# A change to a kernel

A Trainium2 kernel in Tile. Each change is traced through the code before it is run; then its result is given, and at the end why.

## The inputs

From the reference program:

~~~python
D_MODEL = 1024
BATCH = 1
SEQ = 256
DEPTH = 1
EPS = 1e-6
HEAD_DIM = 64
ROPE_THETA = 10000.0
NSA_HEADS = 8
NSA_KV_GROUPS = 2
NSA_GROUP = NSA_HEADS // NSA_KV_GROUPS
NSA_WIDTH = NSA_HEADS * HEAD_DIM
KV_WIDTH = NSA_KV_GROUPS * HEAD_DIM
CMP_BLOCK = 32
CMP_STRIDE = 16
CMP_HIDDEN = 128
SEL_BLOCK = 64
SEL_TOPK = 16
WINDOW = 512
Q_CHUNK = 32
FORCE_BONUS = 1000.0
HGRN_HEADS = 4
HGRN_EXPAND = 128
HGRN_HEAD_V = 128
HGRN_WIDTH = HGRN_HEADS * HGRN_EXPAND
HGRN_V_WIDTH = HGRN_HEADS * HGRN_HEAD_V
HGRN_CHUNK = 32
PEER_HEADS = 8
PEER_NKEYS = 128
PEER_NEXPERTS = PEER_NKEYS * PEER_NKEYS
PEER_QDIM = 256
PEER_TOPK = 16
PEER_TOK_CHUNK = 128
IN_SPLITS = (NSA_WIDTH, KV_WIDTH, KV_WIDTH, KV_WIDTH, KV_WIDTH, KV_WIDTH, KV_WIDTH, 3 * NSA_HEADS, HGRN_WIDTH, HGRN_WIDTH, HGRN_V_WIDTH, HGRN_V_WIDTH, 2 * D_MODEL)
IN_COLS = NSA_WIDTH + 6 * KV_WIDTH + 3 * NSA_HEADS + 2 * HGRN_WIDTH + 2 * HGRN_V_WIDTH + 2 * D_MODEL
kernel_name = 'nsa_hgrn2_peer_hybrid_block'
~~~

The reference program's inputs, by name, type and shape:

~~~text
x: float32 [1, 256, 1024]
c: float32 [1, 1024]
w_ada: float32 [1, 1024, 6144]
b_ada: float32 [1, 6144]
g_mix: float32 [1, 1024]
g_ffn: float32 [1, 1024]
w_in: float32 [1, 1024, 5400]
cmp_pos_k: float32 [1, 32, 64]
cmp_pos_v: float32 [1, 32, 64]
w_ck1: float32 [1, 2048, 128]
w_ck2: float32 [1, 128, 64]
w_cv1: float32 [1, 2048, 128]
w_cv2: float32 [1, 128, 64]
hgrn_lb_logits: float32 [2, 512]
hgrn_out_norm: float32 [1, 128]
w_branch: float32 [1, 2, 512, 1024]
w_out: float32 [1, 1024, 1024]
w_peer_q: float32 [1, 1024, 2048]
peer_sub_keys: float32 [1, 2, 8, 128, 128]
peer_u: float32 [1, 16384, 1024]
peer_v: float32 [1, 16384, 1024]
g_final: float32 [1024]
~~~

## The kernel

This version passes the check below. Parts that the changes do not touch are left out, as marked.

~~~python
from contextlib import ExitStack, nullcontext
from itertools import chain
import numpy as np
import concourse.bass as bass
import concourse.tile as tile
from concourse import mybir
from concourse._compat import with_exitstack
from concourse.masks import make_identity
F32 = mybir.dt.float32
F32R = mybir.dt.float32r
BF = mybir.dt.bfloat16
F16 = mybir.dt.float16
U32 = mybir.dt.uint32
AF = mybir.ActivationFunctionType
OP = mybir.AluOpType
AX = mybir.AxisListType
P = 128
D = 1024
T = 256
ND = D // P
NT = T // P
# ... lines 22 to 27 stand in the diff
NG = 2
# ... lines 29 to 37 stand in the diff
_o = 0
for _n, _w in (("c", 8), ("b", 48), ("gm", 8), ("gf", 8), ("ng", 1), ("lb", 8), ("pk", 16), ("pv", 16),
               ("ck2", 64), ("cv2", 64)):
    _SMALL[_n] = (_o, _w)
    _o += _w
NSMALL = _o
_CONST = {}
_o = 0
for _n, _w in (("cos", 128), ("sin", 128)):
# ... lines 47 to 50 left out
def ap_of(t, offset, dims):
    return bass.AP(tensor=t.tensor, offset=t.offset + offset, ap=[list(t.ap[0])] + dims)
@with_exitstack
def hybrid_block(ctx: ExitStack, tc: tile.TileContext, A):
    nc = tc.nc
    base = ctx.enter_context(tc.tile_pool(name="base", bufs=1))
    stream = ctx.enter_context(tc.tile_pool(name="stream", bufs=4))
    psum = ctx.enter_context(tc.tile_pool(name="psum", bufs=2, space=bass.MemoryType.PSUM))
    pre = ExitStack()
    pp = pre.enter_context(tc.tile_pool(name="pre", bufs=1))
    def ahead_of(name):
        return tc.high_priority(AHEAD[name]) if name in AHEAD else nullcontext()
    def load(src):
        r = stream.tile([P, WMAX], F32, name="raw", bufs=4)
        r = r[:, :src.shape[-1]]
        nc.sync.dma_start(r, src)
        return r
    def split_into(hi, lo, src, hook=None):
        nc.scalar.copy(hi, src)
        trail = lambda: nc.vector.tensor_tensor(lo, src, hi.bitcast(F32), op=OP.subtract)
        (hook or (lambda t: t()))(trail)
    def split_raw(r, into=None, hook=None):
        n = r.shape[-1]
        if into is not None:
            split_into(into[0], into[1], r, hook)
            return into
        hi = stream.tile([P, WMAX], F32R, name="hi", tag="hl", bufs=HL)[:, :n]
        lo = stream.tile([P, WMAX], F32R, name="lo", tag="hl", bufs=HL)[:, :n]
        split_into(hi, lo, r, hook)
        return hi, lo
    def split(src):
        with ahead_of("split"):
            return split_raw(load(src))
    def mm(out, l, r, start, stop):
        nc.tensor.matmul(out, l, r, start=start, stop=stop, skip_group_check=True)
    def mm3(out, lh, ll, rh, rl, start, stop):
        mm(out, lh, rh, start, False)
        mm(out, lh, rl, False, False)
        mm(out, ll, rh, False, stop)
    def pa(name):
        return psum.tile([P, 512], F32, name=name, tag="a", bufs=2)
    def ps(name):
        return psum.tile([P, 512], F32, name=name, tag="s", bufs=2)
    def py(name):
        return psum.tile([P, 512], F32, name=name, tag="y", bufs=4)
    small = base.tile([P, NSMALL], F32, name="small")
    nc.sync.dma_start(small, A["small"])
    S = {n: small[:, o:o + w] for n, (o, w) in _SMALL.items()}
    xT = base.tile([P, ND, T], F32, name="xT")
    for b in range(2):
        nc.sync.dma_start(xT[:, 4 * b:4 * b + 4], A["x"][:, 4 * b:4 * b + 4])
    const = pp.tile([P, NCONST], F32, name="const")
    C = {n: const[:, o:o + w] for n, (o, w) in _CONST.items()}
    ident = base.tile([P, P], F32, name="ident")
    make_identity(nc, ident)
    ones = base.tile([P, P], F32, name="ones")
    nc.vector.memset(ones, 1.0)
    warm = base.tile([P, 1], F32, name="warm")
    epsc = base.tile([P, 1], F32, name="epsc")
    nc.vector.memset(epsc, EPS)
    reset = pp.tile([P, T], F32, name="reset")
# ... lines 112 to 128 stand in the diff
            ada_sum(k, j)
            yield
        nc.vector.tensor_tensor(mod[:, k], mod[:, k], S["b"][:, k * ND:(k + 1) * ND], op=OP.add)
        if k == 4:
            nc.vector.scalar_tensor_tensor(modA[:, 1], mod[:, k], 1.0, S["gf"], op0=OP.add, op1=OP.mult)
    def advance(it, n=1):
        for _ in range(n):
            next(it, None)
    def rsqrt_start(r, ms, sums, scale):
        nc.vector.tensor_scalar(ms, sums, scale, EPS, op0=OP.mult, op1=OP.add)
        nc.scalar.activation(r, sums, AF.Abs_reciprocal_sqrt, bias=epsc, scale=scale)
    def rsqrt_step(r, ms, t):
        nc.vector.tensor_tensor(t, r, r, op=OP.mult)
        nc.vector.scalar_tensor_tensor(t, t, -0.5, ms, op0=OP.mult, op1=OP.mult)
        nc.vector.scalar_tensor_tensor(r, t, 1.5, r, op0=OP.add, op1=OP.mult)
    def rsqrt_to(r, ms, t, sums, scale):
        rsqrt_start(r, ms, sums, scale)
        rsqrt_step(r, ms, t)
    def rsqrt(pool, sums, n, scale, name, tag, bufs):
        ms, r, t = (pool.tile([P, n], F32, name=name + k, tag=tag, bufs=bufs) for k in "mrt")
        rsqrt_to(r, ms, t, sums, scale)
        return r
    def preload(func, after=None):
        nc.scalar.activation(warm, ones[:, 0:1] if after is None else after, func)
    ms_ = tc.manual_schedule()
    ms_.__enter__()
    pss = ps("ssq")
    nc.scalar.activation(cs, S["c"], AF.Sigmoid)
    nc.vector.tensor_tensor(cs, cs, S["c"], op=OP.mult)
    pcr = [py("pcr").rearrange("p (j q) -> p j q", j=4) for b in range(2)]
    for dt in range(ND):
        mm(pcr[dt // 4][:, dt % 4], cs[:, dt:dt + 1].to_broadcast([P, P]), ident, True, True)
    lbt = S["lb"].rearrange("p (r h) -> p r h", r=2)
    lb = base.tile([P, 6, 4], F32, name="lbw")
    nc.vector.tensor_tensor(lb[:, 2], lbt[:, 0], lbt[:, 1], op=OP.max)
    nc.vector.tensor_tensor(lb[:, 3], lbt[:, 0], lb[:, 2], op=OP.subtract)
    nc.vector.tensor_tensor(lb[:, 4], lbt[:, 1], lb[:, 2], op=OP.subtract)
    nc.scalar.activation(lb[:, 3:5], lb[:, 3:5], AF.Exp)
    preload(AF.Abs_reciprocal_sqrt)
    for b in range(2):
        nc.scalar.copy(crow[:, 512 * b:512 * b + 512], pcr[b].rearrange("p j q -> p (j q)"))
    xr = pp.tile([P, ND, T], F32, name="xr", tag="y8", bufs=2)
    for b in range(2):
        x4 = xT[:, 4 * b:4 * b + 4]
        nc.vector.tensor_tensor(xr[:, 4 * b:4 * b + 4], x4, x4, op=OP.mult)
        nc.vector.tensor_tensor(xr[:, 4 * b:4 * b + 2], xr[:, 4 * b:4 * b + 2], xr[:, 4 * b + 2:4 * b + 4], op=OP.add)
        for dt in range(4 * b, 4 * b + 2):
            mm(pss[:, :T], ones, xr[:, dt], dt == 0, dt == 5)
    hh = base.tile([P, ND, T], F32R, name="hh", tag="H", bufs=2)
    hl = base.tile([P, ND, T], F32R, name="hlo", tag="H", bufs=2)
    bg = base.tile([P, ND], F32, name="bg")
    nc.vector.scalar_tensor_tensor(bg, S["b"][:, ND:2 * ND], 1.0, S["gm"], op0=OP.add, op1=OP.mult)
    room = [pp.tile([P, 8, 512], F32, name="wf", tag="mg"), pp.tile([P, 4, 512], F32, name="wf2", tag="y8", bufs=2)]
    room += [pp.tile([P, 2, 512], F32, name="wf3", tag="p4", bufs=3) for i in range(3)]
    room = [t[:, i] for t in room for i in range(t.shape[1])]
    of = [(pa if i < 2 else py)("col").rearrange("p (a c) -> p a c", a=2) for i in range(2 * NG)]
    def f_some(j):
        for i in range(4 * NG):
            w = room[NG * j + i // 4][:, i % 4 * P:i % 4 * P + P]
            mm(of[i // 2][:, i % 2], w, xr[:, j], j == 0 and i % 2 == 0, j == ND - 1)
    def remainder(j):
        nc.vector.tensor_tensor(hl[:, j], xr[:, j], hh[:, j].bitcast(F32), op=OP.subtract)
    for j in range(ND):
        col = slice(j, j + 1)
        ada_sum(1, j)
# ... lines 194 to 231 left out
    ada = chain(ada_col(2), ada_col(4), ada_col(3))
    def tform(w, out, rh=None, rl=None):
        wh, wl = w
        rh, rl = (hh, hl) if rh is None else (rh, rl)
        for dt in range(ND):
            c = slice(dt * P, (dt + 1) * P)
            mm(out, wh[:, c], rh[:, dt], dt == 0, False)
            mm(out, wh[:, c], rl[:, dt], False, False)
        for dt in range(ND):
            c = slice(dt * P, (dt + 1) * P)
            mm(out, wl[:, c], rh[:, dt], False, dt == ND - 1)
    def rowform(src, n=256):
# ... lines 244 to 250 left out
        for hf in range(-(-ND // m)):
            rows = range(m * hf, min(m * hf + m, ND))
            wh, wl = split(src[hf][:, :len(rows) * n])
# ... lines 254 to 310 left out
    def queries(i):
# ... lines 312 to 315 left out
        pt = ps("pqT").rearrange("p (j a t) -> p j a t", j=2, a=NT)
# ... lines 317 to 322 left out
    R = {}
    def k_transpose(rot, name):
        kT[name] = pp.tile([P, 2, T], F32, name="kT" + name)
        nc.gpsimd.memset(kT[name], 0.0)
        pt = ps("pk").rearrange("p (a t) -> p a t", a=4)
        for tt in range(NT):
# ... lines 329 to 332 left out
    def cmp_rows(dup, pos, name):
        pt = ps("pc").rearrange("p (g t) -> p g t", g=2)
# ... lines 335 to 337 left out
        r = pp.tile([P, 16, 2, 15], F32, name="R" + name, tag="t2k", bufs=T2K)
# ... lines 339 to 348 left out
        R[name] = (rh, rl)
# ... lines 350 to 355 left out
        for tt in range(NT):
# ... lines 357 to 374 left out
        for tt in range(NT):
# ... lines 376 to 386 left out
    def compress(name):
        ph = ps("ph")
        rh, rl = R[name]
        for hf in range(2):
# ... lines 391 to 403 left out
        pt = ps("pht")
# ... lines 405 to 437 left out
    def softmax_gate(pS, nh, nk, prob, g24, clamp):
        st = pp.tile([P, 4, 8], F32, name="st", bufs=4)
# ... lines 440 to 444 left out
        for h in range(nh):
            nc.scalar.activation(prob[:, h], pS[:, h], AF.Exp, bias=st[:, 1, h:h + 1], scale=0.125,
                                 accum_out=st[:, 2, h:h + 1])
# ... lines 448 to 455 left out
    def attend(tt, bi, br, g):
# ... lines 457 to 459 left out
        if tt not in pos_:
            pos_[tt] = py("po").rearrange("p (j t) -> p j t", j=4)
        po = pos_[tt]
# ... lines 463 to 473 left out
        for kb in range(tt + 1):
            pt = ps("pT").rearrange("p (h t) -> p h t", h=4)
# ... lines 476 to 481 left out
    def attend_cmp(tt):
        assert done.count(tt) == 4
        qs = slice(tt * P, (tt + 1) * P)
        po = pos_[tt]
# ... lines 486 to 492 left out
        pt = ps("pTc").rearrange("p (g t) -> p g t", g=4)
# ... lines 494 to 510 left out
        nc.scalar.activation(f, f, AF.Identity, scale=-1.0, bias=ones[:, 0:1])
# ... lines 512 to 514 left out
        nc.scalar.activation(ki, bcum, AF.Exp, scale=-1.0)
# ... lines 516 to 524 left out
    def within():
        ke, ki = rec["ke"], rec["ki"]
        rec["ker"] = ker = pp.tile([P, NT, 4, P], F32, name="ker", tag="ker")
        for tt in range(NT):
            s = slice(tt * P, (tt + 1) * P)
            pt = ps("pke").rearrange("p (h t) -> p h t", h=4)
# ... lines 531 to 552 left out
    def recur(c):
        tt, cc = c // 4, c % 4
        if cc == 0:
            rec["po"] = py("poh").rearrange("p (h t) -> p h t", h=4)
        po, eb, ker, v = rec["po"], rec["eb"], rec["ker"], hv[0]
        if cc == 0:
            for h in range(4):
                mm(po[:, h], v[:, tt, h * P:(h + 1) * P], AT[tt][:, h], h == 0, False)
        rs = slice(32 * cc, 32 * cc + 32)
        if c > 0:
            for h in range(4):
                mm(po[:, h, rs], state[0][:, h], qd[h // 2][:, h % 2, c * 32:(c + 1) * 32], False, cc == 3 and h == 3)
        if c < 7:
            pkv = py("pkv").rearrange("p (h t) -> p h t", h=4)
# ... lines 567 to 570 left out
            if c == 0:
                nc.scalar.copy(new, pkv)
            else:
                for h in range(4):
                    nc.vector.scalar_tensor_tensor(new[:, h], state[0][:, h], eb[:, h, c * 32 + 31:c * 32 + 32],
                                                   pkv[:, h], op0=OP.mult, op1=OP.add)
            state[0] = new
        if cc == 3:
            oraw[tt] = pp.tile([P, 4, P], F32, name="oraw", tag="t2b", bufs=5)
            nc.scalar.copy(oraw[tt], po)
    def recur_norm(tt):
        s = slice(tt * P, (tt + 1) * P)
        on = oraw[tt]
        sq = pp.tile([P, 512], F32, name="sqh", tag="t2k", bufs=T2K)
        nc.scalar.activation(sq, on.rearrange("p h t -> p (h t)"), AF.Square)
        pq = ps("pq")
        mm(pq, ones, sq, True, True)
# ... lines 588 to 591 left out
        split_into(ohh[:, :, s], ohl[:, :, s], on)
    count = {}
    for ch in ORDER:
        i = count.get(ch, 0)
# ... lines 596 to 603 left out
        elif ch == "a":
            advance(ada)
        elif ch == "M":
# ... lines 607 to 609 left out
        elif ch.isdigit():
# ... lines 611 to 615 left out
                    attend(j // 5, *((2, "w", 0), (2, "w", 1), (1, "s", 0), (1, "s", 1))[j % 5])
        else:
            with ahead_of(ch):
                {"f": forget, "p": lambda: rec_query(i), "g": lambda: rec_gate(i), "q": lambda: queries(0),
                 "Q": lambda: queries(1), "K": keys_cs, "W": keys_w, "V": values_cs, "h": lambda: rec_value(0),
                 "H": lambda: rec_value(1), "x": lambda: compress("k"), "X": lambda: compress("v"),
                 "c": compressed_k, "C": compressed_v, "d": decays, "e": within, "r": lambda: recur(i)}[ch]()
    assert n_merge == 8 and count["r"] == 8 and count["p"] == count["g"] == 2
    preload(AF.Abs_reciprocal_sqrt, mg[:, 15, 0:1])
# ... lines 625 to 650 stand in the diff
        return ready[used[0] - 1]
    with ahead_of("br"):
        prefetch()
        prefetch()
    ctx.enter_context(tc.manual_schedule())
    yh = pp.tile([P, ND, T], F32R, name="yh", tag="y8", bufs=2)
    yl = pp.tile([P, ND, T], F32R, name="yl", tag="y8", bufs=2)
    for cp in range(4):
        pb = []
        for br, (zh, zl) in enumerate(((oah, oal), (ohh, ohl))):
            wh, wl = take()
            o = pa("pbr").rearrange("p (a t) -> p a t", a=2)
            for a in range(2):
                for kt in range(4):
                    c = slice(kt * 256 + a * P, kt * 256 + a * P + P)
                    mm3(o[:, a], wh[:, c], wl[:, c], zh[:, kt], zl[:, kt], kt == 0, kt == 3)
            yb = pp.tile([P, 2, T], F32, name="yb%d" % br, tag="t2k", bufs=T2K)
            pb.append(yb)
            def evac(trail):
                nc.vector.tensor_tensor(yb, o, mg[:, 8 * br + 2 * cp:8 * br + 2 * cp + 2], op=OP.mult)
                if br == 1:
                    nc.vector.tensor_tensor(pb[0], pb[0], pb[1], op=OP.add)
                    nc.scalar.copy(yh[:, 2 * cp:2 * cp + 2], pb[0])
                trail()
            prefetch(evac)
            if 2 * cp + br in ADA_BR:
                advance(ada)
        nc.vector.tensor_tensor(yl[:, 2 * cp:2 * cp + 2], pb[0], yh[:, 2 * cp:2 * cp + 2].bitcast(F32), op=OP.subtract)
    pss = ps("ssq2")
    hx = base.tile([P, ND, T + 2], F32R, name="hx", tag="H", bufs=2)
    hy = base.tile([P, ND, T + 2], F32R, name="hy", tag="H", bufs=2)
    def pair(name, n, zh, zl, before_last=None):
        o = [py(name)[:, :n] for j in range(2)]
        w = [take(), take()]
        for dt in range(ND):
            c = slice(dt * P, (dt + 1) * P)
            for j in range(2):
                mm(o[j], w[j][0][:, c], zh[:, dt], dt == 0, False)
            mm(o[0], w[0][1][:, c], zh[:, dt], False, False)
            for j in range(2):
                mm(o[j], w[j][0][:, c], zl[:, dt], False, j == 0 and dt == ND - 1)
        for dt in range(ND):
            mm(o[1], w[1][1][:, dt * P:(dt + 1) * P], zh[:, dt], False, dt == ND - 1)
        return o
    prefetch()
    sqa = None
    for j in range(ND):
        if j == 0:
            o2 = pair("pout", T, yh, yl)
        if j > 1:
            o = pa("pout")[:, :T]
            tform(take(), o, yh, yl)
# ... lines 703 to 705 left out
        def evac(trail):
            nc.vector.scalar_tensor_tensor(xT[:, j], o, mod[:, 2, j:j + 1], xT[:, j], op0=OP.mult, op1=OP.add)
            nc.scalar.activation(hx[:, j, :T], xT[:, j], AF.Identity, scale=A1)
            trail()
            nc.vector.scalar_tensor_tensor(hy[:, j, :T], xT[:, j], A1, hx[:, j, :T].bitcast(F32), op0=OP.mult,
                                           op1=OP.subtract)
        prefetch(evac)
        sq = pp.tile([P, T], F32, name="sq", tag="t2k", bufs=T2K)
        nc.scalar.activation(sq, xT[:, j], AF.Square)
        if j == 0:
            sqa = sq
        else:
            sqn = pp.tile([P, T], F32, name="sqa", tag="t2k", bufs=T2K)
            nc.vector.tensor_tensor(sqn, sqa, sq, op=OP.add)
            sqa = sqn
        if j == 3:
            advance(ada, 99)
            shc = base.tile([P, ND, 2], F32, name="shc")
            nc.vector.memset(shc, 0.0)
            nc.vector.tensor_copy(shc[:, :, 0], mod[:, 3])
            nc.scalar.copy(hx[:, :, T:], shc)
            nc.vector.tensor_tensor(hy[:, :, T:], shc, hx[:, :, T:].bitcast(F32), op=OP.subtract)
    prefetch()
    o2 = pair("pq16", T + 2, hx, hy)
    mm(pss[:, :T], ones, sqa, True, True)
    prefetch()
    r2t = [base.tile([P, T], F32, name="r2%d" % i) for i in range(1)]
    r2 = r2t[0]
    t2 = [pp.tile([P, T], F32, name="r2" + k, tag="r1k", bufs=3) for k in "mt"]
# ... lines 735 to 751 stand in the diff
    i1T = pe.tile([P, T], F16, name="i1T")
    i2T = pe.tile([P, T], F16, name="i2T")
    gth = pe.tile([P, T], F16, name="gth")
    gtl = pe.tile([P, T], F16, name="gtl")
    iota = pe.tile([P, P, 4], F16, name="iota")
# ... lines 757 to 768 stand in the diff
        for b in range(4):
            o = py("psc").rearrange("p (h k) -> p h k", h=4)
            for h in range(4):
                hp = 4 * b + h
# ... lines 773 to 778 stand in the diff
        for v, m, i in rows:
            nc.vector.max_index(i[:, 0:8], m[:, 0:8], v)
        for v, m, i in rows:
            nc.vector.match_replace(v, m[:, 0:8], v, -3.0e38)
        yield 1.2
        for v, m, i in rows:
            nc.vector.max(m[:, 8:16], v)
        for v, m, i in rows:
            nc.vector.max_index(i[:, 8:16], m[:, 8:16], v)
        yield 0.8
    def topk(tt, sco):
        s = slice(tt * P, (tt + 1) * P)
        vals = sc(256).rearrange("p (h p2 k) -> p h p2 k", h=8, p2=2)
        idx = sc(256).bitcast(U32).rearrange("p (h p2 k) -> p h p2 k", h=8, p2=2)
        for h in range(8):
            yield from top16([(sco[:, 2 * h + i], vals[:, h, i], idx[:, h, i]) for i in range(2)])
        nc.vector.tensor_tensor(comb[:, :, :64].rearrange("p h (i j) -> p h i j", i=4),
                                vals[:, :, 0, 0:4, None].to_broadcast([P, 8, 4, 16]),
                                vals[:, :, 1, None, :].to_broadcast([P, 8, 4, 16]), op=OP.add)
        nc.vector.tensor_tensor(comb[:, :, 64:].rearrange("p h (i j) -> p h i j", i=12),
                                vals[:, :, 0, 4:16, None].to_broadcast([P, 8, 12, 4]),
                                vals[:, :, 1, None, 0:4].to_broadcast([P, 8, 12, 4]), op=OP.add)
        top = sc(128).rearrange("p (h k) -> p h k", h=8)
        pos = sc(128).bitcast(U32).rearrange("p (h k) -> p h k", h=8)
        for h in range(0, 8, 2):
            yield from top16([(comb[:, h + i], top[:, h + i], pos[:, h + i]) for i in range(2)])
# ... lines 805 to 810 left out
        nc.vector.scalar_tensor_tensor(fi, fi, -12.0, f4, op0=OP.add, op1=OP.max)
        nc.vector.tensor_scalar(f4, fi, 16.0, None, op0=OP.mult)
        nc.vector.tensor_scalar(ft, fi, 4.0, 48.0, op0=OP.mult, op1=OP.add)
        nc.vector.tensor_tensor(f4, f4, ft, op=OP.min)
        ij = sc(128).bitcast(F16).rearrange("p (a n) -> p a n", a=2)
        nc.vector.tensor_copy(ij[:, 0], fi)
        nc.vector.tensor_tensor(ij[:, 1], fp, f4, op=OP.subtract)
        yield 1.4
        ix16 = sc(128).bitcast(F16).rearrange("p (h p2 k) -> p h p2 k", h=8, p2=2)
        nc.vector.tensor_copy(ix16, idx)
        sel = sc(256).rearrange("p (a n) -> p a n", a=2)
        for a in range(2):
            nc.vector.tensor_tensor(oh, ij[:, a, :, None].to_broadcast([P, P, 16]),
                                    rank[:, None, :].to_broadcast([P, P, 16]), op=OP.is_equal)
            yield 2.2
            oh4 = oh.rearrange("p (h k) r -> p h k r", h=8)
            nc.vector.tensor_tensor(oh4, oh4, ix16[:, :, a, None, :].to_broadcast([P, 8, 16, 16]), op=OP.mult)
            yield 1.14
            nc.vector.tensor_reduce(sel[:, a], oh, axis=AX.X, op=OP.add)
            yield 2.2
        g = sc(128).rearrange("p (h k) -> p h k", h=8)
        gs = sc(8)
        nc.vector.tensor_tensor(g, top, top[:, :, 0:1].to_broadcast([P, 8, 16]), op=OP.subtract)
        nc.scalar.activation(g, g, AF.Exp)
        yield 0.2
        yield 1.4
        nc.vector.tensor_reduce(gs, g, axis=AX.X, op=OP.add)
        nc.vector.reciprocal(gs, gs)
# ... lines 839 to 844 stand in the diff
        nc.tensor.transpose(pt[:, 1], sel[:, 1], ident)
        nc.tensor.transpose(pt[:, 2], g.rearrange("p h k -> p (h k)"), ident)
        yield 0.0
        nc.scalar.copy(i1T[:, s], pt[:, 0])
        nc.scalar.copy(i2T[:, s], pt[:, 1])
        nc.scalar.copy(gth[:, s], pt[:, 2])
# ... lines 851 to 935 stand in the diff
        while budget[0] > 0:
            c = next(it, None)
# ... lines 938 to 958 stand in the diff
        nc.scalar.copy(bq[:, j:j + 1], o[:, T:T + 1])
        nc.scalar.activation(qp[:, j], qp[:, j], AF.Identity, bias=bq[:, j:j + 1])
    query(0, o2[0], lambda: None)
    before = o2[1]
    for j in range(2, 17):
        o = before
        if j < 16:
            before = py("pq16")[:, :T + 2]
            tform(take(), before, hx, hy)
            prefetch(lambda trail: query(j - 1, o, trail))
        else:
            query(j - 1, o, lambda: None)
        if j == 4:
            nc.sync.dma_start(keys, A["keys"])
        if 3 <= j < 7:
            k = 2 * (j - 3)
            nc.vector.tensor_tensor(h2[:, k:k + 2], xT[:, k:k + 2], r2[:, None, :].to_broadcast([P, 2, T]), op=OP.mult)
# ... lines 976 to 1037 stand in the diff
    ang = np.arange(T, dtype=np.float32)[:, None] * inv[None, :]
    cos = np.cos(ang).astype(np.float32)
    sin = np.sin(ang).astype(np.float32)
    cosf = np.concatenate([cos, cos], 1).reshape(NT, P, 64).transpose(1, 0, 2).reshape(P, 128)
    sinf = np.concatenate([-sin, sin], 1).reshape(NT, P, 64).transpose(1, 0, 2).reshape(P, 128)
    p = np.arange(P)
    mask = np.zeros((P, 256), np.float32)
    mask[:, 128:][p[None, :] > p[:, None]] = NEG
    maskc = np.full((NT, P, 32), NEG, np.float32)
    for tt in range(NT):
# ... lines 1048 to 1050 left out
    maskc = maskc.transpose(1, 0, 2).reshape(P, 64)
    blk = ((p[:, None] // 32 == p[None, :] // 32) & (p[:, None] <= p[None, :])).astype(np.float32)
    return np.concatenate([cosf, sinf], 1).astype(np.float32), np.concatenate([mask, maskc, blk], 1).astype(np.float32)
def _layout(inp):
    a = {k: np.asarray(v) for k, v in inp.items()}
    out = {}
    out["x"] = a["x"][0].T.reshape(ND, P, T).transpose(1, 0, 2)
    col = lambda v: v.reshape(-1, P).T
    pos = lambda v: v.reshape(16, 2, 64).transpose(1, 2, 0).reshape(P, 16)
    w = a["w_in"][0]
    heads = list(HEADS)
    q = w[:, 0:512].reshape(D, 8, 64)[:, heads].reshape(D, 512)
    kc, vc, ks, vs, kw, vw = (w[:, 512 + 128 * i:640 + 128 * i] for i in range(6))
    gl = w[:, 1280:1304].reshape(D, 8, 3).transpose(0, 2, 1).reshape(D, 24)
    hq, hf, hi, hg = (w[:, 1304 + 512 * i:1816 + 512 * i] for i in range(4))
    mg = w[:, 3352:5400]
    out["small"] = np.concatenate([
        col(a["c"][0]), col(a["b_ada"][0]), col(a["g_mix"][0]), col(a["g_ffn"][0]), col(a["hgrn_out_norm"][0]),
# ... lines 1069 to 1076 stand in the diff
    out["w_vg"] = np.concatenate([vg, np.zeros((P, 280), vg.dtype)], 1).reshape(P, 3, 840).transpose(1, 0, 2)
    tcol = lambda m: m.reshape(ND, P, -1, P).transpose(2, 1, 0, 3).reshape(-1, P, 1024)
    out["w_col"] = tcol(np.concatenate([hf, hq, hg, mg], 1))
    out["w_first"] = np.concatenate([hf, hq, hg], 1).reshape(ND, P, 3, 512).transpose(2, 0, 1, 3)
    for n in ("k", "v"):
        out["w_c" + n] = (a["w_c%s1" % n][0].reshape(2, 8, 2, 64, P).transpose(0, 2, 3, 1, 4).reshape(2, P, 1024))
    wb = a["w_branch"][0]
    b0 = wb[0].reshape(8, 64, D)[heads].reshape(512, D)
    out["w_br"] = np.stack([b0, wb[1]]).reshape(2, 4, P, 4, 256).transpose(0, 3, 2, 1, 4).reshape(2, 4, P, 1024)
    out["w_out"] = tcol(a["w_out"][0])
# ... lines 1087 to 1095 stand in the diff
    from concourse.bass_utils import run_bass_kernel_spmd as _run
    nc = _bacc.Bacc("TRN2", target_bir_lowering=False, num_devices=1)
    arrays, args = {}, {}
    for name, a in _layout(inputs).items():
        arrays[f"in_{name}_dram"] = a
        args[name] = nc.dram_tensor(f"in_{name}_dram", a.shape, mybir.dt.from_np(a.dtype), kind="ExternalInput").ap()
    args["out"] = nc.dram_tensor("out_0_dram", (T, D), F32, kind="ExternalOutput").ap()
    with tile.TileContext(nc) as tc:
        hybrid_block(tc, args)
    r = _run(nc, [arrays], core_ids=[0])
    return r.results[0]["out_0_dram"].reshape(1, T, D)
~~~

## The check

Each version is built for the chip and then run in the instruction-level simulator with its race detector on. The run must end, and the outputs must be finite and agree with the reference within bounds. A version can fail by a data race, a semaphore race, a deadlock, NaN or inf, wrong values, a read of memory that it has not written, or a refusal by the build. The simulator fills memory that was never written with NaN and refuses most reads of bytes that still belong to an earlier tile. Tile gives a tile its slot at its first write; tiles of one tag take their slots in the order in which the code first writes them, while other ready work may be reordered; a deadlock over slots is found when the kernel is built.

## Change 1, to the kernel above

~~~diff
--- before.py
+++ after.py
@@ -22,6 +22,9 @@
 EPS = 1e-6
 NEG = -1e30
 GS = 2.0 ** 14
+DT = 192
+NS = T - DT
+NJ = P * NS // P
 WMAX = 1024
 T2K = 6
 HL = 6
@@ -29,9 +32,7 @@
 ORDER = "hafpHgpaadgeaWQaaarVrKaqarrararXrxaCacr2301NM45a8M76aM9aaMMaaMaMaaaMa"
 AHEAD = dict(C=400, K=60, W=10, X=30, br=60, c=200, d=10, f=100, p=10, rn=30, split=30, x=10)
 ADA_BR = [0,1,2,3]
-KA = 34
-BU = 1.4
-BV = 1.2
+BU = 2.3
 TC = 8
 HEADS = (0, 4, 1, 5, 2, 6, 3, 7)
 _SMALL = {}
@@ -112,17 +113,12 @@
     nc.vector.memset(reset, 1.0)
     nc.vector.memset(ap_of(reset, 0, [[32, 8], [1, 1]]), 0.0)
     cs = base.tile([P, ND], F32, name="cs")
-    crow = pp.tile([P, D], F32, name="crow")
+    crow = base.tile([P, D], F32, name="crow")
     mod = base.tile([P, 6, ND], F32, name="mod")
     modA = base.tile([P, 2, ND], F32, name="modA")
-    def ada_step(acc, dt, first):
-        r = load(A["ada"][dt])
-        if first:
-            nc.vector.tensor_scalar(acc, r, cs[:, dt:dt + 1], None, op0=OP.mult)
-        else:
-            nc.vector.scalar_tensor_tensor(acc, r, cs[:, dt:dt + 1], acc, op0=OP.mult, op1=OP.add)
-    def ada_sum(k, j):
-        r = load(A["ada_t"][k, j])
+    def ada_sum(k, j, r=None):
+        if r is None:
+            r = load(A["ada_t"][k, j])
         nc.vector.scalar_tensor_tensor(r, r, 1.0, crow, op0=OP.mult, op1=OP.mult, accum_out=mod[:, k, j:j + 1])
     def ada_col(k):
         for j in range(ND):
@@ -625,26 +621,31 @@
     srcs = [A["w_br"][br, cp] for cp in range(4) for br in range(2)] + [A["w_out"][j] for j in range(ND)]
     srcs += [A["w_pq"][j] for j in range(16)]
     n_pre = len(srcs)
-    srcs += [A["u"][k] for k in range(P)] + [A["v"][k] for k in range(P)]
-    ready, last, ahead = [], [], []
+    ready, ahead = [], []
+    tabs = [A["u"][k] for k in range(P)] + [A["v_row"][k * P:(k + 1) * P] for k in range(P)]
+    held = []
     used = [0]
+    def table_ahead():
+        i = len(held)
+        if i >= len(tabs):
+            return
+        tag = "raw" if i % 5 in (0, 3) or i < 3 else "hl"
+        r = stream.tile([P, WMAX], F32, name="tab", tag=tag, bufs=4 if tag == "raw" else HL)
+        nc.sync.dma_start(r, tabs[i])
+        held.append(r)
     def load_ahead():
         i = len(ready) + len(ahead)
         if i < len(srcs):
             ahead.append(load(srcs[i]))
+        elif len(held) < 3:
+            table_ahead()
     def prefetch(hook=None):
         i = len(ready)
         if i >= len(srcs):
             return
         while len(ahead) < 1:
             load_ahead()
-        into = None
-        k = i - (len(srcs) - 4)
-        if k >= 0:
-            if k == 0:
-                last.append(pe.tile([P, 8, D], F32R, name="last", tag="ga"))
-            into = [last[0][:, 2 * k + a] for a in range(2)]
-        ready.append(split_raw(ahead.pop(0), into, hook))
+        ready.append(split_raw(ahead.pop(0), None, hook))
         load_ahead()
     def take():
         used[0] += 1
@@ -735,17 +736,14 @@
     rsqrt_to(r2, t2[0], t2[1], pss[:, :T], 1.0 / D)
     pre.close()
     pe = ctx.enter_context(tc.tile_pool(name="peer", bufs=1, reuse_waits="tile"))
-    GB = pe.tile([P, (P - KA) * T], F32, name="gb")
-    ga = pe.tile([P, KA, T], F32, name="ga", tag="ga")
-    gb = GB.rearrange("p (k t) -> p k t", t=T)
-    scr = GB[:, (64 - KA) * T:]
-    def G(k, n):
-        assert k >= KA or k + n <= KA
-        return gb[:, k - KA:k - KA + n] if k >= KA else ga[:, k:k + n]
-    off = [0]
-    def sc(n, shape=None, dt=F32):
-        a = scr[:, off[0]:off[0] + n]
+    GB = pe.tile([P, P * DT], F32, name="gb")
+    W = GB.rearrange("p (k t) -> p k t", t=DT)
+    h2 = pe.tile([P, ND, T], F32, name="h2")
+    off = [P * DT - 15900]
+    def sc(n, dt=F32):
+        a = GB[:, off[0]:off[0] + n]
         off[0] += n
+        assert off[0] <= P * DT
         return a
     keys = sc(2048)
     qp = sc(16 * T).rearrange("p (h t) -> p h t", h=16)
@@ -757,12 +755,16 @@
     nc.gpsimd.iota(iota, pattern=[[1, P], [0, 4]], base=0, channel_multiplier=0, allow_small_or_imprecise_dtypes=True)
     rank = sc(64).bitcast(F16)[:, :16]
     nc.gpsimd.iota(rank, pattern=[[1, 16]], base=0, channel_multiplier=0, allow_small_or_imprecise_dtypes=True)
-    h2 = GB[:, :ND * T].rearrange("p (a t) -> p a t", a=ND)
     bq = sc(16)
     u4, u2 = sc(128).bitcast(U32), sc(128).bitcast(U32)
     comb = sc(896).rearrange("p (h k) -> p h k", h=8)
     fp, f4, fi, ft = sc(128), sc(128), sc(128), sc(128)
     oh = sc(1024).bitcast(F16).rearrange("p (n r) -> p n r", r=16)
+    own = pe.tile([P, 2, P], F32, name="own")
+    pairs = pe.tile([P, 2, NJ], F32, name="pairs")
+    act = pe.tile([P, 2, NJ], F32, name="act")
+    hrow = pe.tile([P, D], F32, name="hrow")
+    two = pe.tile([P, NS], F32, name="two")
     def scores(tt):
         s = slice(tt * P, (tt + 1) * P)
         sco = sc(2048).rearrange("p (h k) -> p h k", h=16)
@@ -773,6 +775,7 @@
                 mm(o[:, h], qp[:, hp, s], keys[:, hp * P:(hp + 1) * P], h == 0, True)
             nc.scalar.copy(sco[:, 4 * b:4 * b + 4], o)
         return sco
+    n_first = [0]
     def top16(rows):
         for v, m, i in rows:
             nc.vector.max(m[:, 0:8], v)
@@ -839,6 +842,12 @@
         nc.vector.tensor_scalar(gs, gs, GS, None, op0=OP.mult)
         nc.vector.tensor_tensor(g, g, gs[:, :, None].to_broadcast([P, 8, 16]), op=OP.mult)
         yield 0.6
+        if tt == NT - 1:
+            nc.vector.scalar_tensor_tensor(own[:, 0].bitcast(U32), sel[:, 1], float(P), sel[:, 0], op0=OP.mult,
+                                           op1=OP.add)
+            nc.vector.tensor_copy(own[:, 1], g.rearrange("p h k -> p (h k)"))
+            spread()
+            n_first[0] = 1
         yield 1.4
         pt = ps("pidx").rearrange("p (a t) -> p a t", a=4)
         nc.tensor.transpose(pt[:, 0], sel[:, 0], ident)
@@ -851,85 +860,107 @@
         yield 1.4
         nc.vector.tensor_tensor(gtl[:, s], pt[:, 2], gth[:, s], op=OP.subtract)
         yield 0.3
-    def g_phase(hf):
-        n = T // TC
+    def spread():
+        nc.vector.tensor_copy(pairs[NS:], own[NS:, :, NJ:])
+        nc.gpsimd.dma_start(pairs[:NS], own[NS:, :, :NJ])
+    gat = []
+    def room():
+        if not gat:
+            for i in range(2):
+                g = base.tile([P, 2, D], F32, name="gat", tag="H", bufs=2)
+                gat.extend((g[:, 0], g[:, 1]))
+        gat.append(gat.pop(0))
+        return gat[-1]
+    def fetch(table, j):
+        r = room()
+        nc.gpsimd.indirect_dma_start(out=r, out_offset=None, in_=A[table],
+                                     in_offset=bass.IndirectOffsetOnAxis(ap=pairs[:, 0, j:j + 1].bitcast(U32), axis=0))
+        return r
+    def ada_last(j):
+        r = room()
+        nc.gpsimd.dma_start(r, A["ada_t"][5, j])
+        return r
+    AHEAD_G = 3
+    def sparse():
+        todo = [("u_row", j) for j in range(NJ)] + [(None, j) for j in range(ND)] + [("v_row", j) for j in range(NJ)]
+        came = []
+        def get():
+            if todo:
+                what, j = todo.pop(0)
+                came.append((what, j, ada_last(j) if what is None else fetch(what, j)))
+        for i in range(AHEAD_G):
+            get()
+        while came:
+            what, j, r = came.pop(0)
+            if what == "u_row":
+                nc.vector.scalar_tensor_tensor(r, r, 1.0, hrow, op0=OP.mult, op1=OP.mult,
+                                               accum_out=act[:, 0, j:j + 1])
+                if j == NJ - 1:
+                    nc.scalar.activation(act[:, 0], act[:, 0], AF.Gelu_apprx_tanh)
+            elif what is None:
+                ada_sum(5, j, r)
+                if j == 0:
+                    nc.vector.scalar_tensor_tensor(act[:, 1], act[:, 0], 1.0 / GS, pairs[:, 1], op0=OP.mult,
+                                                   op1=OP.mult)
+                if j == ND - 1:
+                    nc.vector.tensor_tensor(mod[:, 5], mod[:, 5], S["b"][:, 5 * ND:], op=OP.add)
+            elif j == 0:
+                nc.vector.tensor_scalar(acc[0], r, act[:, 1, j:j + 1], None, op0=OP.mult)
+            else:
+                nc.vector.scalar_tensor_tensor(acc[0], r, act[:, 1, j:j + 1], acc[0], op0=OP.mult, op1=OP.add)
+            get()
+            yield 1.25
+    acc = [hrow]
+    n_gated, n_keys = [0], [0]
+    def g_phase():
+        n = DT // TC
         ab, po = {}, {}
         def tok(x, c, m):
             x = x[:, c * TC:(c + 1) * TC].rearrange("p (b t) -> p b t", t=4)
             return x[:, :, None, :].to_broadcast([P, TC // 4, m, 4])
+        io = iota[:, None].to_broadcast([P, TC // 4, P, 4])
         for c in range(n + 2):
             if c < n:
-                oe = pe.tile([P, TC // 4, 64, 4], F16, name="oe", bufs=1)
-                nc.vector.tensor_tensor(oe, iota[:, None, 64 * hf:64 * hf + 64].to_broadcast([P, TC // 4, 64, 4]),
-                                        tok(i2T, c, 64), op=OP.is_equal)
+                oe = pe.tile([P, TC // 4, P, 4], F16, name="oe", bufs=1)
+                nc.vector.tensor_tensor(oe, io, tok(i2T, c, P), op=OP.is_equal)
                 oa = pe.tile([P, TC // 4, P, 4], F16, name="oa", bufs=2)
-                nc.vector.tensor_tensor(oa, iota[:, None].to_broadcast([P, TC // 4, P, 4]), tok(i1T, c, P),
-                                        op=OP.is_equal)
-                ob = pe.tile([P, 2, TC // 4, 64, 4], F16, name="ob", bufs=2)
-                nc.vector.tensor_tensor(ob[:, 0], oe, tok(gth, c, 64), op=OP.mult)
-                nc.vector.tensor_tensor(ob[:, 1], oe, tok(gtl, c, 64), op=OP.mult)
+                nc.vector.tensor_tensor(oa, io, tok(i1T, c, P), op=OP.is_equal)
+                yield 1.4
+                ob = pe.tile([P, 2, TC // 4, P, 4], F16, name="ob", bufs=2)
+                nc.vector.tensor_tensor(ob[:, 0], oe, tok(gth, c, P), op=OP.mult)
+                nc.vector.tensor_tensor(ob[:, 1], oe, tok(gtl, c, P), op=OP.mult)
                 ab[c] = (oa, ob)
-            yield 1.6
+            yield 1.4
             if 0 < c <= n:
                 oa, ob = ab.pop(c - 1)
-                po[c - 1] = ps("pG").rearrange("p (t k) -> p t k", k=64)
-                for t in range(TC):
-                    for a in range(2):
-                        mm(po[c - 1][:, t], oa[:, t // 4, :, t % 4], ob[:, a, t // 4, :, t % 4], a == 0, a == 1)
+                po[c - 1] = []
+                for b in range(TC // 4):
+                    o = ps("pG").rearrange("p (t k) -> p t k", k=P)
+                    po[c - 1].append(o)
+                    for t in range(4):
+                        for a in range(2):
+                            mm(o[:, t], oa[:, b, :, t], ob[:, a, b, :, t], a == 0, a == 1)
             if c > 1:
-                g = po.pop(c - 2).rearrange("p t k -> p k t")
-                for k, m in ((0, KA), (KA, 64 - KA)) if hf == 0 else ((0, 64),):
-                    w = G(64 * hf + k, m)[:, :, (c - 2) * TC:(c - 1) * TC]
-                    nc.vector.scalar_tensor_tensor(w, g[:, k:k + m], 1.0 / GS, w, op0=OP.mult, op1=OP.mult)
-                yield 0.62
-    tail = GB
-    x2 = tail[:, 0:2048].rearrange("p (a c) -> p a c", a=NT)
-    gf = tail[:, 2048:3072]
-    gfin = tail[:, 3072:4096]
-    bf = tail[:, 4096:5120]
-    out_sb = tail[:, 5120:7168].rearrange("p (a c) -> p a c", a=NT)
-    acc = tail[:, 7168:8192]
-    st = pe.tile([P, 32], F32, name="st")
-    def late():
-        nc.sync.dma_start(gfin, bass.AP(tensor=A["g_final"].tensor, offset=A["g_final"].offset, ap=[[0, P], [1, D]]))
-        nc.sync.dma_start(bf, bass.AP(tensor=A["b_gf"].tensor, offset=A["b_gf"].offset, ap=[[0, P], [1, D]]))
-        preload(AF.Abs_reciprocal_sqrt)
-        for dt in range(ND):
-            ada_step(acc, dt, dt == 0)
-            yield 2.4
-        yield 1.2
-        for c in range(2):
-            cs_ = slice(c * 512, (c + 1) * 512)
-            o = ps("pgf")
-            mm(o, ones, acc[:, cs_], True, True)
-            yield 1.2
-            nc.vector.tensor_tensor(gf[:, cs_], o, bf[:, cs_], op=OP.add)
-        for n in range(NT):
-            for b in range(2):
-                o = ps("px2").rearrange("p (a c) -> p a c", a=4)
-                for j in range(4):
-                    nc.tensor.transpose(o[:, j], xT[:, 4 * b + j, n * P:(n + 1) * P], ident)
-                nc.scalar.copy(x2[:, n, 512 * b:512 * b + 512], o.rearrange("p a c -> p (a c)"))
-                yield 1.2
-    def gated(n, c):
-        p = slice(c * 512, (c + 1) * 512)
-        y = Y[2 * n + c]
-        nc.vector.tensor_tensor(out_sb[:, n, p], y, gf[:, p], op=OP.mult)
-        nc.vector.tensor_tensor(x2[:, n, p], x2[:, n, p], out_sb[:, n, p], op=OP.add)
-        nc.scalar.activation(y, x2[:, n, p], AF.Square, accum_out=st[:, 2 * n + c:2 * n + c + 1])
-        if n * c == 0:
-            nc.vector.tensor_tensor(out_sb[:, n, p], x2[:, n, p], gfin[:, p], op=OP.mult)
-    def finish(n):
-        ss, ms, r, t = (st[:, 4 + 4 * n + i:5 + 4 * n + i] for i in range(4))
-        nc.vector.tensor_tensor(ss, st[:, 2 * n:2 * n + 1], st[:, 2 * n + 1:2 * n + 2], op=OP.add)
-        rsqrt_to(r, ms, t, ss, 1.0 / D)
-        for c in range(2):
-            p = slice(c * 512, (c + 1) * 512)
-            if n * c == 0:
-                nc.scalar.activation(out_sb[:, n, p], out_sb[:, n, p], AF.Copy, scale=r)
-            else:
-                nc.vector.scalar_tensor_tensor(out_sb[:, n, p], x2[:, n, p], r, gfin[:, p], op0=OP.mult, op1=OP.mult)
-            nc.sync.dma_start(A["out"][n * P:(n + 1) * P, p], out_sb[:, n, p])
+                kd = n_keys[0]
+                for b, o in enumerate(po.pop(c - 2)):
+                    g = o.rearrange("p t k -> p k t")
+                    t0 = (c - 2) * TC + 4 * b
+                    if kd:
+                        w = W[:, :kd, t0:t0 + 4]
+                        nc.vector.scalar_tensor_tensor(w, g[:, :kd], 1.0 / GS, w, op0=OP.mult, op1=OP.mult)
+                    if kd < P:
+                        nc.scalar.activation(W[:, kd:, t0:t0 + 4], g[:, kd:], AF.Copy, scale=1.0 / GS)
+                n_gated[0] = (c - 1) * TC
+                yield 1.0
+    def gelu(k, o):
+        nd = n_gated[0]
+        if nd:
+            g = pe.tile([P, 2, DT], F32, name="gl", bufs=2)
+            nc.scalar.activation(g[:, :, :nd], o[:, :, :nd], AF.Gelu_apprx_tanh)
+            nc.vector.tensor_tensor(W[:, k:k + 2, :nd], g[:, :, :nd], W[:, k:k + 2, :nd], op=OP.mult)
+        if nd < DT:
+            nc.scalar.activation(W[:, k:k + 2, nd:], o[:, :, nd:], AF.Gelu_apprx_tanh)
+        n_keys[0] = k + 2
     budget = [0.0]
     def spend(it, more):
         budget[0] = min(budget[0] + more, 4.0)
@@ -938,21 +969,6 @@
             if c is None:
                 return
             budget[0] -= c
-    W = {}
-    def w_split(k, n):
-        if k == 0:
-            wh = stream.tile([P, WMAX], F32R, name="w0", tag="hl", bufs=HL)
-            wh = wh.rearrange("p (a k t) -> p a k t", a=2, t=T)
-        else:
-            wh = base.tile([P, ND, T], F32R, name="wh", tag="H", bufs=2).rearrange("p (a k) t -> p a k t", a=2)
-        split_into(wh[:, 0, :n], wh[:, 1, :n], G(k, n))
-        for i in range(n):
-            W[k + i] = (wh[:, 0, i], wh[:, 1, i])
-    def part(n, c, k, a, first, last):
-        s = slice(n * P, (n + 1) * P)
-        cs_ = slice(c * 512, (c + 1) * 512)
-        vh, vl = ready[n_pre + P + k]
-        mm(Y[2 * n + c], W[k][1 if a == 1 else 0][:, s], (vl if a == 2 else vh)[:, cs_], first, last)
     def query(j, o, trail):
         nc.vector.tensor_tensor(qp[:, j], o[:, :T], r2, op=OP.mult)
         trail()
@@ -976,62 +992,95 @@
         if 5 <= j < 13:
             k = j - 5
             nc.scalar.activation(h2[:, k], h2[:, k], AF.Identity, scale=modA[:, 1, k:k + 1], bias=mod[:, 3, k:k + 1])
-    hh = base.tile([P, ND, T], F32R, name="hh", tag="H", bufs=2)
-    hl = base.tile([P, ND, T], F32R, name="hlo", tag="H", bufs=2)
-    for j in range(ND):
-        nc.vector.tensor_copy(hh[:, j], h2[:, j])
-        nc.vector.tensor_tensor(hl[:, j], h2[:, j], hh[:, j].bitcast(F32), op=OP.subtract)
+    while len(held) < 10:
+        table_ahead()
     sco = [scores(0), scores(1)]
-    work = None
+    h2d = pe.tile([P, ND, 2, NS], F32, name="h2d", tag="oa", bufs=2)
+    nc.vector.tensor_tensor(two, ident[:, :NS], ident[:, NS:], op=OP.add)
+    nc.scalar.copy(h2d, h2[:, :, None, DT:].to_broadcast([P, ND, 2, NS]))
+    work = chain(topk(1, sco[1]), topk(0, sco[0]), g_phase())
+    rows = sparse()
     for k in range(P):
         if k % 2 == 0:
-            o = pa("pu").rearrange("p (a t) -> p a t", a=2)
-        tform(take(), o[:, k % 2])
-        prefetch()
+            o = pa("pu")[:, :2 * DT].rearrange("p (a t) -> p a t", a=2)
+        r = held[k]
+        for dt in range(ND):
+            mm(o[:, k % 2], r[:, dt * P:(dt + 1) * P], h2[:, dt, :DT], dt == 0, dt == ND - 1)
+        table_ahead()
+        if k == 0:
+            for b in range(2):
+                pt = ps("phr").rearrange("p (a c) -> p a c", a=4)
+                for j in range(4):
+                    nc.tensor.transpose(pt[:, j], h2d[:, 4 * b + j].rearrange("p a t -> p (a t)"), ident)
+                nc.scalar.copy(hrow[:, 512 * b:512 * b + 512], pt.rearrange("p a c -> p (a c)"))
         if k % 2:
-            nc.scalar.activation(G(k - 1, 2), o, AF.Gelu_apprx_tanh)
-        if k == 0:
-            work = chain(topk(0, sco[0]), topk(1, sco[1]))
-        if k == 64:
-            advance(work, 9999)
-            work = g_phase(0)
-            budget[0] = 0.0
-        if k == P - 3:
-            advance(work, 9999)
-            w_split(0, 2)
-            work = g_phase(1)
-            advance(work, 1)
-        elif k < P - 3:
-            spend(work, BU)
-    Y = [py("Y%d" % i) for i in range(4)]
-    budget[0] = 0.0
-    w_split(2, 4)
+            gelu(k - 1, o)
+        if n_first[0]:
+            if n_gated[0] in (0, DT) or k % 2:
+                advance(rows)
+        spend(work, BU - (1.25 if n_first[0] and (n_gated[0] in (0, DT) or k % 2) else 0.0))
+    advance(work, 9999)
+    Y = [py("Y%d" % i).rearrange("p (a t) -> p a t", a=2) for i in range(4)]
+    def part(j, k, first, last):
+        mm(Y[j // 2][:, j % 2, :DT], held[P + k][:, j * P:(j + 1) * P], W[:, k], first, last)
+    tail = GB
+    x2 = tail[:, 0:2048].rearrange("p (a t) -> p a t", a=ND)
+    gfin = tail[:, 2048:3072]
+    out_sb = tail[:, 3072:5120].rearrange("p (a c) -> p a c", a=NT)
+    junk = tail[:, 5120:5632]
+    st = pe.tile([P, 32], F32, name="st")
     for k in range(P - 4):
-        for a in range(2):
-            for n in range(NT):
-                for c in range(2):
-                    part(n, c, k, a, k == 0 and a == 0, False)
+        for j in range(ND):
+            part(j, k, k == 0 and j % 2 == 0, False)
+        table_ahead()
+        if k < 110 and k % 8 != 7:
+            advance(rows, 2 if k < 30 and k % 2 else 1)
+        elif k >= 110:
+            advance(rows, 9)
+        if k == 40:
+            nc.sync.dma_start(gfin, bass.AP(tensor=A["g_final"].tensor, offset=A["g_final"].offset,
+                                            ap=[[0, P], [1, D]]))
+            preload(AF.Abs_reciprocal_sqrt)
+    advance(rows, 9999)
+    for j in range(ND):
+        mm(Y[j // 2][:, j % 2, DT:], acc[0][:, j * P:(j + 1) * P], two, False, False)
+    R = {}
+    def rows_of(j):
         for n in range(NT):
-            for c in range(2):
-                part(n, c, k, 2, False, False)
-        prefetch()
-        if k >= P - 6:
-            prefetch()
-        if k % 4 == 3:
-            if k == 59:
-                advance(work, 9999)
-                work = late()
-                budget[0] = 0.0
-            w_split(k + 3, min(4, P - k - 3))
-        spend(work, BV)
-    for i in range(2 * NT):
-        n, c = i // 2, i % 2
+            b = j // 4
+            if j % 4 == 0:
+                R[n, b] = (pa if n == 0 else ps)("pr").rearrange("p (a c) -> p a c", a=4)
+            nc.tensor.transpose(R[n, b][:, j % 4], x2[:, j, n * P:(n + 1) * P], ident)
+    def squares(n, b, a, m, i):
+        nc.scalar.activation(junk[:, :m * P].rearrange("p (a c) -> p a c", c=P), R[n, b][:, a:a + m], AF.Square,
+                             accum_out=st[:, 4 * n + i:4 * n + i + 1])
+    for j in range(ND):
         for k in range(P - 4, P):
-            for a in range(3):
-                part(n, c, k, a, False, k == P - 1 and a == 2)
-        gated(n, c)
-        if c:
-            finish(n)
+            part(j, k, False, k == P - 1)
+        if j:
+            rows_of(j - 1)
+        nc.vector.scalar_tensor_tensor(x2[:, j], Y[j // 2][:, j % 2], mod[:, 5, j:j + 1], xT[:, j], op0=OP.mult,
+                                       op1=OP.add)
+        for n in range(NT):
+            if j == 4:
+                squares(n, 0, 0, 4, 0)
+                nc.vector.tensor_tensor(out_sb[:, n, :512], R[n, 0].rearrange("p a c -> p (a c)"), gfin[:, :512],
+                                        op=OP.mult)
+            elif j > 5:
+                squares(n, 1, (0, 2)[j - 6], (2, 1)[j - 6], j - 5)
+    rows_of(ND - 1)
+    for n in range(NT):
+        squares(n, 1, 3, 1, 3)
+    for n in range(NT):
+        ss, ms, r, t = (st[:, 8 + 4 * n + i:9 + 4 * n + i] for i in range(4))
+        nc.vector.tensor_reduce(ss, st[:, 4 * n:4 * n + 4], axis=AX.X, op=OP.add)
+        rsqrt_to(r, ms, t, ss, 1.0 / D)
+        nc.scalar.activation(out_sb[:, n, :512], out_sb[:, n, :512], AF.Copy, scale=r)
+        nc.vector.scalar_tensor_tensor(out_sb[:, n, 512:], R[n, 1].rearrange("p a c -> p (a c)"), r, gfin[:, 512:],
+                                       op0=OP.mult, op1=OP.mult)
+        for c in range(2):
+            p = slice(c * 512, (c + 1) * 512)
+            nc.sync.dma_start(A["out"][n * P:(n + 1) * P, p], out_sb[:, n, p])
 def _constants():
     half = 32
     inv = (np.float32(10000.0) ** (-np.arange(half, dtype=np.float32) / np.float32(half))).astype(np.float32)
@@ -1069,8 +1118,7 @@
         a["hgrn_lb_logits"].reshape(2, 4, P).transpose(2, 0, 1).reshape(P, 8), pos(a["cmp_pos_k"][0]),
         pos(a["cmp_pos_v"][0]), a["w_ck2"][0], a["w_cv2"][0]], 1)
     out["const"], out["masks"] = _constants()
-    out["ada"] = a["w_ada"][0][:, 5 * D:].reshape(ND, P, D)
-    out["ada_t"] = a["w_ada"][0][:, :5 * D].T.reshape(5, ND, P, D)
+    out["ada_t"] = a["w_ada"][0].T.reshape(6, ND, P, D)
     rows = np.concatenate([q, kc, ks, kw, vw, hi], 1)
     out["w_row"] = rows.reshape(2, 4, P, 6, 256).transpose(3, 0, 2, 1, 4).reshape(6, 2, P, 1024)
     vg = np.concatenate([vc, vs, gl], 1).reshape(ND, P, 280).transpose(1, 0, 2).reshape(P, ND * 280)
@@ -1087,9 +1135,9 @@
     out["w_pq"] = tcol(a["w_peer_q"][0])
     out["keys"] = a["peer_sub_keys"][0].transpose(3, 1, 0, 2).reshape(P, 2048)
     out["u"] = a["peer_u"][0].reshape(P, P, ND, P).transpose(1, 3, 2, 0).reshape(P, P, 1024)
-    out["v"] = a["peer_v"][0].reshape(P, P, 1024).transpose(1, 0, 2)
+    out["u_row"] = a["peer_u"][0].reshape(P, P, 1024).transpose(1, 0, 2).reshape(P * P, 1024)
+    out["v_row"] = a["peer_v"][0].reshape(P, P, 1024).transpose(1, 0, 2).reshape(P * P, 1024)
     out["g_final"] = a["g_final"]
-    out["b_gf"] = a["b_ada"][0, 5 * D:]
     return {k: np.ascontiguousarray(v) for k, v in out.items()}
 def kernel(**inputs):
     import concourse.bacc as _bacc
~~~

### Trace

**1. Hunks in order.**
- Constants: DT=192, NS=64, NJ=64; KA and BV go, BU=2.3.
- `crow` moves to `base`; `ada_step` goes; `ada_sum` may take a given row.
- `srcs` loses the u and v tables and keeps w_br, w_out and w_pq. `table_ahead` loads F32 tables under tags `raw` (4) and `hl` (6). `prefetch` loses its `into` case.
- `GB` becomes [P, 128*192]; `h2` becomes its own tile; scratch starts at 24576-15900=8676.
- New tiles `own`, `pairs`, `act`, `hrow`, `two`.
- `topk` gains `own` and `spread()`; new `room`, `fetch`, `sparse`; `g_phase` and `gelu` are rewritten.
- The main u loop, the v loop and the tail are rewritten, with PSUM tags a, s, y.
- Layout: `ada_t` has 6 parts; `u_row` and `v_row` appear.

**2. Table slots.** Does preloading ten tables block? `tag = "raw" if i % 5 in (0, 3) or i < 3` puts 0,1,2,3,5,8 on raw and 4,6,7,9 on hl. Raw has four slots, so table 5 waits for `held[0]` and table 8 for `held[1]`. Their readers are the matmuls of k=0 and k=1, which need h2 and tables 0 and 1, not a later load on the sync queue. Each table waits for an earlier tile of its tag, and tables are consumed in index order. The waits form no cycle at run time. Whether the builder takes a first write ahead of the old tile's reader in code order depends on the unprinted behaviour of the manual schedule. No fault is claimed here.

**3. Does `prefetch` still do all that its callers need?** The list has 8 w_br, 8 w_out and 16 w_pq entries: 32. The function opens with

`i = len(ready)` / `if i >= len(srcs): return`

and runs the hook only inside `split_raw(ahead.pop(0), None, hook)`. Before the change, 256 table entries followed these 32, so a hook in this region never met the early return. Now it can. The calls, by hand:
- two under `ahead_of("br")`: ready 2;
- four cp times two br, each `prefetch(evac)`: ready 10;
- `prefetch()` before the out loop: 11;
- eight `prefetch(evac)`: 19;
- `prefetch()` before `pair("pq16", ...)`: 20; `prefetch()` after it: 21.

Lines 703 to 705 are left out; they could only add calls, which would bring the end of the list nearer.

**4. The query loop.** `for j in range(2, 17)` runs, for j below 16, `tform(take(), before, hx, hy)` and `prefetch(lambda trail: query(j - 1, o, trail))`.
- j=2: len(ready) is 21, entry 21 is split, query(1) runs, ready 22.
- j=7: len(ready) is 26, query(6) runs, ready 27.
- j=12: len(ready) is 31, query(11) runs, ready 32.
- j=13: len(ready) is 32, not below 32; the function returns and query(12) never runs.
- j=14 and j=15: the same; query(13) and query(14) never run.
- j=16: the else branch calls `query(15, o, lambda: None)`.

The takes agree: 8+8+2+14=32, so `take` does not run out of entries and nothing stops the trace. The evacuations of three PSUM results are silently dropped.

**5. Who else writes qp 12 to 14?** `query` holds the write `nc.vector.tensor_tensor(qp[:, j], o[:, :T], r2, op=OP.mult)` and the in-place Identity after it. `qp` is `sc(16 * T)` in GB, at floats 10724 to 14820; columns 12 to 14 are floats 13796 to 14564. Before `scores`, the printed writes into GB are the keys DMA (8676 to 10724), the `rank` iota (from 14820), `bq`, and the other qp columns. `h2` no longer lies in GB. `W` is written only by `gelu` and `g_phase`, later. Nothing fills these bytes.

**6. Who reads them?** `sco = [scores(0), scores(1)]` runs, for b=3, h=0..2, `mm(o[:, h], qp[:, hp, s], keys[...])` with hp 12, 13, 14. These matmuls take operand bytes that no instruction of this tile wrote. GB is allocated after `pre.close()`, so the bytes are either fresh (NaN) or the contents of a tile of the closed pool, and a read of either is what the check rejects. Tile orders accesses that exist; it cannot supply a missing write.

**7. Scratch size.** Printed requests: 2048+4096 (keys, qp), 64+16+256+896+512+1024, two score tiles of 2048, two topk sets of 1316. That is 15640 of 15900. Lines 805 to 810 are left out; with no scratch request there the assert holds.

**8. Scratch overlaid by W.** `rank` starts at 14820/192, about row 77. Summing the printed yields, the two topk runs cost about 84 units; the first nears its end around k=17, and the second then gets about 1.05 units per k and ends near k=60. Gelu first touches row 77 at k=77. No overwrite is seen on that estimate.

**9. Sparse path.** `own` is sel1*128+sel0, matching the (i2, i1) row order of `u_row` and `v_row`. Tokens 192 to 255 sit on partitions 64 to 127 of tile 1; the vector copy takes pairs 64 to 127 and the DMA moves pairs 0 to 63 to partitions 0 to 63. `two` adds the two halves. With three rows ahead in four `gat` halves, a row is consumed before its half comes round again. `hrow` is reused as the accumulator only after the last u row in code order.

**10. Y banks.** `k == 0 and j % 2 == 0` starts each bank once. The Trainium skill's PSUM page says that such a start clears the bits of the whole 2 KiB bank, and that a later write without it overwrites where a bit is clear. So the odd half and columns 192 to 255 start clean.

**11. Names.** `room` and `R` are rebound after the printed uses of the earlier objects. `two`, `act` and `pairs` are written before their reads.

**12. Weighing.** The lost hooks of step 4 are fixed at trace time and hold on every schedule: three of the sixteen query columns are never written and `scores` reads them before the u loop begins. NaN further on or wrong values would only follow from that read. The forecast is a refused read of unwritten or foreign bytes in the score matmuls, at hp 12.

Verdict before the run: it reads memory that it has not written, or goes out of bounds (chance of passing: 4 in 100).

### Result

The version read memory that it had not written, or went out of bounds.

~~~text
RuntimeError: Attempt to read data for sbuf tensor gb_2988 (id: 395) accessed memory that's potentially conflicting with
  - yb0_2484 (line 668, id: 325)
  - sq_2833 (line 714, id: 374)
~~~

## Trying a fix

Steps 3 to 6 found it: the emptied list makes `prefetch` return before its hook, so `query` never writes `qp` columns 12 to 14. The message's tensor `gb` is `GB`; `yb0` and `sq` are old `t2k` tiles of the closed pool `pre`, whose bytes those columns cover. The return must still run the hook.

~~~diff
--- before.py
+++ after.py
@@ -643,4 +643,6 @@
         i = len(ready)
         if i >= len(srcs):
+            if hook is not None:
+                hook(lambda: None)
             return
         while len(ahead) < 1:
~~~

At j = 13, 14 and 15 the return now calls `query` with an empty trail, as the else branch already does for column 15. All sixteen columns of `qp` are then written before `scores`. No tile is added, and no split is pending, so the empty trail loses nothing. The risk is a second fault behind the first: the gather path, the scratch under `W` or the tail, none of which the stopped run vouches for. Chance of passing: 86 in 100.

The patched version passed the check.

The run confirms that the three missing `query` calls were the fault the check stopped on, and that no later part of the change fails this check; the patched version was not run on a chip. The patch cures the fault by restoring the writes and gives up nothing of the change. The query loop could instead call `query` itself once `srcs` is used up. The list is not "emptied": it is 32 entries long and used up.

## Why change 1 failed

The rule is that work handed to `prefetch` as a hook must run whether or not the list still has an entry to split. It follows from the code, because that hook is the only caller of `query` for columns 1 to 14. The refusal of a read of bytes that belong to an earlier tile is the checker's rule. A chip would be harmed too, since stale bytes would enter the expert scores (not run).

The trace in hindsight. Steps 3 to 6 decided it, and recounted they hold. Step 7 has a false sum: the printed requests of one `topk` set are 3\*256+5\*128+8=1416 floats, not 1316, so the total is 15840 of 15900, not 15640. Its conclusion that the assert holds stands, but with 60 floats to spare on the printed requests. The counts of step 3 rest on lines 703 to 705, which are left out, and steps 7 and 8 rest on lines 805 to 810, whose requests and yields are not printed; step 8 is also an estimate. Step 2 left open whether the builder accepts the table slots. The failing version reached the simulator, so it was built, and the patched version with the same slots passed; both settle that doubt for the check only.

To carry over. When a change shortens a list that a prefetch helper walks, count its calls to the last one and check whether work passed as a hook is skipped once the helper returns early.
